# A change to a kernel

A Trainium2 kernel in raw Bass. Each change is traced through the code before it is run; then its result is given, and at the end why.

## The inputs

From the reference program:

~~~python
D_MODEL = 2048
BATCH = 1
SEQ = 256
DEPTH = 1
Q_BLOCK = 128
ROPE_THETA = 10000.0
NORM_EPS = 1e-6
MLA_HEADS = 8
MLA_NOPE_DIM = 128
MLA_ROPE_DIM = 64
MLA_V_DIM = 128
MLA_Q_LORA = 512
MLA_KV_LORA = 256
MLA_OUT = MLA_HEADS * MLA_V_DIM
DIFF_HEADS = 4
DIFF_HEAD_DIM = 128
DIFF_V_DIM = 2 * DIFF_HEAD_DIM
DIFF_W = DIFF_HEADS * 2 * DIFF_HEAD_DIM
DIFF_OUT = DIFF_HEADS * DIFF_V_DIM
MIX_WIDTH = MLA_OUT + DIFF_OUT
IN_SPLITS = (MLA_Q_LORA, MLA_KV_LORA, MLA_ROPE_DIM, DIFF_W, DIFF_W, DIFF_W)
IN_WIDTH = sum(IN_SPLITS)
MEM_TOKENS = 256
X_HEADS = 4
X_HEAD_DIM = 128
X_WIDTH = X_HEADS * X_HEAD_DIM
FFN_HIDDEN = int(math.ceil(8 * D_MODEL / 3 / 256) * 256)
PLE_DIM = 256
HEAD_DIM = 128
ATTN_HEADS = 8
RET_HEADS = 8
ATTN_WIDTH = ATTN_HEADS * HEAD_DIM
RET_WIDTH = RET_HEADS * HEAD_DIM
MIX_WIDTH_2 = ATTN_WIDTH + RET_WIDTH
IN_COLS = 3 * ATTN_WIDTH + 4 * RET_WIDTH
D_FF = -(-(8 * D_MODEL) // (3 * 256)) * 256
MOBA_BLOCK = 256
MOBA_TOPK = 3
MOBA_Q_CHUNK = 32
def setup_inputs(seed=0):
    out = dict(first_inputs(seed))
    for name, value in second_inputs(seed + 1).items():
        if name != "x":
            out[name + "_2"] = value
    return out
def setup_inputs(seed=0):
    import zlib
    import numpy as np
    out = dict(_drawn_inputs(seed))
    spreads = {}
    factors = {'g_q_lat': 8.0,
     'g_kv_lat': 8.0,
     'g_diff_sub': 3.783,
     'g_xattn': 8.0,
     'g_mem': 8.0,
     'g_ffn': 3.384,
     'q_norm_2': 8.0,
     'k_norm_2': 8.0,
     'g_ret_2': 2.997,
     'g_ple_2': 22.25,
     'b_ple_gate_2': 200.0}
    for name, (base, spread) in spreads.items():
        noise = np.random.default_rng([zlib.crc32(name.encode()), seed]).standard_normal(out[name].shape)
        drawn = base * np.exp(spread * noise) if base else spread * noise
        out[name] = __import__('jax').numpy.asarray(drawn.astype(out[name].dtype))
    for name, factor in factors.items():
        out[name] = (out[name] * factor).astype(out[name].dtype)
    return out
~~~

## The kernel

This version passes the check below. Parts that the changes do not touch are left out, as marked.

~~~python
from contextlib import ExitStack, contextmanager
import numpy as np
import concourse.bass as bass
from concourse import mybir
F32 = mybir.dt.float32
F32R = mybir.dt.float32r
I32 = mybir.dt.int32
ALU = mybir.AluOpType
ACT = mybir.ActivationFunctionType
AX = mybir.AxisListType
P = 128
T = 256
TT = T // P
D = 2048
KC = D // P
CB = 4
NB = CB * P
UK = 2
UE = UK * NB
RING = 4
MLA_H, NOPE, ROPE, Q_LAT, KV_LAT = 8, 128, 64, 512, 256
DIFF_H = 4
# ... lines 23 to 26 left out
GROUPS = (4, 4, 3)
# ... lines 28 to 32 left out
BCOLS = CB * T
# ... lines 34 to 53 left out
U_RES = D // NB * (KC // UK)
U_XO = D // NB * (CB // UK)
U_MLP = 2 * sum(GROUPS) * (KC // UK) + sum(D // NB * g * CB // UK for g in GROUPS)
U_IN2 = 14 * (KC // UK)
U_PLE = D // NB * (PLE // P // UK)
# ... lines 59 to 65 stand in the diff
    def __init__(self):
        self.fixed, self.per, self.turn = 0, 0, None
    def add(self, n=1):
        self.fixed += n
        return self.value()
# ... lines 71 to 75 left out
def turns(engine, n, counts):
# ... lines 77 to 81 left out
    for tally, per in counts.items():
        assert tally.fixed - start[tally] == per, (tally.fixed - start[tally], per)
        tally.fixed += (n - 1) * per
        tally.turn = None
FIRST_JOBS = [("diff", h) for h in range(DIFF_H)] + [("mla", h) for h in range(MLA_H)]
CROSS_JOBS = [("cross", h) for h in range(X_H)]
# ... lines 88 to 93 stand in the diff
KEPT = ("diff", "ret")
SPLIT = ("mla", "cross", "moba")
def outputs_at(n0, n_jobs, step):
    return [n for n in range(n0, n0 + n_jobs) if n - n0 + (1 if JOBS[n][0] == "ret" else 3) == step]
def two_blocks(nc: bass.Bass, stream, x_in, vectors, consts, tables, positions, out):
    with ExitStack() as ctx:
        def sb(name, shape, dt=F32):
            return ctx.enter_context(nc.sbuf_tensor(name, shape, dt))
        def sem(name):
            return ctx.enter_context(nc.semaphore(name))
# ... lines 104 to 107 left out
        norm_hi = sb("norm_hi", [P, KC * T], F32R)
        norm_lo = sb("norm_lo", [P, KC * T], F32R)
        mix_hi = sb("mix_hi", [P, KC * T], F32R)
        mix_lo = sb("mix_lo", [P, KC * T], F32R)
        heads = sb("heads", [P, 14 * BCOLS])
        tmp_a = sb("tmp_a", [P, BCOLS])
        tmp_b = sb("tmp_b", [P, BCOLS])
        tmp_c = sb("tmp_c", [P, BCOLS])
# ... lines 116 to 120 left out
        r_main = sb("r_main", [P, T + TT])
# ... lines 122 to 127 left out
        acc = ctx.enter_context(nc.psum_tensor("acc", [P, 2, BCOLS], F32))
        pt = ctx.enter_context(nc.psum_tensor("pt", [P, 2, 2 * T], F32))
        po = ctx.enter_context(nc.psum_tensor("po", [P, 2, 2 * T], F32))
        raw_landed = [sem(f"raw_landed{i}") for i in range(RING)]
# ... lines 132 to 137 left out
        raw_read = sem("raw_read")
        w_used = sem("w_used")
        block_taken = sem("block_taken")
        rows_ready = sem("rows_ready")
        squares_ready = sem("squares_ready")
        tile_squares = sem("tile_squares")
        sums_ready = sem("sums_ready")
# ... lines 145 to 148 left out
        hi_ready = sem("hi_ready")
# ... lines 150 to 153 left out
        heads_ready = sem("heads_ready")
        scores_done = sem("scores_done")
        nmax_ready = sem("nmax_ready")
        exp_ready = sem("exp_ready")
# ... lines 158 to 168 left out
        def chunks(t, first, n=CB):
            return t[:, first * T:(first + n) * T]
        def block_of(t, b):
            return t[:, bass.ds(b * BCOLS, BCOLS)]
# ... lines 173 to 184 left out
        DQ, DK, DV, QN, QR, KN, MV, KR = 0, 8, 16, 24, 32, 36, 44, 52
        XK, XV, XQ = 0, 4, 8
        AQ, AK, AV, RQ, RK, RV, RG = 0, 8, 16, 24, 32, 40, 48
        PP = 0
        NU = KC // UK
        NBD = D // NB
# ... lines 191 to 193 left out
        def _(sp):
            def load(r, slot):
                sp.dma_start(raw[:, slot, :], stream[bass.ds(r, 1)].rearrange("o p n -> (o p) n"))\
                    .then_inc(raw_landed[slot], 16)
            def load_x(b):
                sp.dma_start(block_of(x, b), block_of(x_in, b)).then_inc(x_landed[b], 16)
# ... lines 200 to 205 left out
            with sp.Fori(0, RAWS // RING - 1) as i:
                for s in range(RING):
                    sp.wait_ge(raw_read, i * RING + (s + 1))
                    load(i * RING + (RING + s), s)
            for r in range(RAWS // RING * RING, RAWS):
                sp.wait_ge(raw_read, r - RING + 1)
                load(r, r % RING)
            for b in range(NBD):
                sp.wait_ge(out_ready, b + 1)
                sp.dma_start(block_of(out, b), block_of(x, b)).then_inc(out_stored, 16)
            sp.wait_ge(out_stored, 16 * NBD)
        @block.gpsimd
        def _(pool):
# ... lines 219 to 221 left out
            pool.wait_ge(heads_ready, ROTATED_FIRST)
            pool.dma_start(tab[:, :], tables).then_inc(tab_landed, 16)
        @block.tensor
        def _(pe):
            units, blocks, operands, seen, tiles, means, rotated, spreads = (Tally() for _ in range(8))
            job = [0]
            norm, mix = (norm_hi, norm_lo), (mix_hi, mix_lo)
# ... lines 229 to 232 left out
            def one_block(n_units, act, k0=0, token_major=False, need=None, mid=None, mid_at=5):
# ... lines 234 to 236 left out
                slot = (blocks.fixed - 1) % 2
                if blocks.fixed > 2:
                    pe.wait_ge(block_taken, blocks.value(2))
                for ki in range(n_units):
                    units.add()
                    s = (units.fixed - 1) % RING
                    pe.wait_ge(raw_read, unit_split())
                    if need:
                        pe.wait_ge(*need(ki))
# ... lines 246 to 267 left out
            def released(n):
                if n >= 0:
                    kind = JOBS[n][0]
                    if kind in KEPT:
                        pe.wait_ge(kept_ready, nth(n, KEPT))
                    else:
                        pe.wait_ge(head_split, nth(n, SPLIT))
            def means_read():
                if means.fixed:
                    pe.wait_ge(ms_ready, means.fixed)
            def token_sums(src, n, ready=None, bank=0, both=False):
                if bank == 0:
                    means_read()
                released(job[0] - 1)
                released(job[0] - 2)
                if ready:
                    pe.wait_ge(*ready)
                for c in range(n):
                    last = pe.matmul(po[:, bank, 0:T], ones[:, :], src[:, c * T:(c + 1) * T],
                              start=c == 0, stop=c == n - 1, skip_group_check=True)
                for t in range(TT if both else 0):
                    for c in range(n):
                        last = pe.matmul(po[:, bank, T + t:T + t + 1], src[:, c * T + t * P:c * T + (t + 1) * P],
# ... lines 291 to 298 stand in the diff
                means_read()
                if job[0]:
                    pe.wait_ge(probsT_ready, nth(transposed[0], SOFT))
            def head_sums(src, per=1):
                pe.wait_ge(tile_squares, tiles.add())
                transposed_read()
                for h in range(4):
                    for t in range(TT):
                        for c in range(per):
                            at = (h * per + c) * T + t * P
                            last = pe.matmul(pt[:, 0, h * TT + t:h * TT + t + 1], src[:, at:at + P], ones[:, 0:1],
                                             start=h == 0 and t == 0 and c == 0, stop=c == per - 1,
                                             skip_group_check=True)
                last.then_inc(sums_done, 1)
                means.add()
            def spread():
                pe.wait_ge(inverse_ready, spreads.add())
                transposed_read()
                for h in range(4):
                    for t in range(TT):
                        at = h % 2 * T + t * P
# ... lines 320 to 334 left out
            def mlp(need):
                for g, n in enumerate(GROUPS):
# ... lines 337 to 343 left out
                    operands.add(n)
                    nd = n * CB // UK
                    with turns(pe, NBD // 2, {units: 2 * nd, blocks: 2}):
                        for _ in range(2):
# ... lines 348 to 354 stand in the diff
                    else:
                        pe.wait_ge(exp_ready, nth(n - 2, SOFT))
                if kind == "ret":
                    for kk in range(TT):
# ... lines 359 to 364 left out
                for comp in range(2 if kind == "diff" else 1):
                    parts = {"diff": [(DQ + 2 * h + comp, DK + 2 * h + comp)],
                             "mla": [(QN + h, KN + h), (QR + h // 2, KR + h % 2)],
                             "cross": [(XQ + h, XK + h)], "moba": [(AQ + h, AK + h)]}[kind]
                    for t in range(TT):
                        width = (t + 1) * P if kind == "moba" else T
                        for i, (q, k) in enumerate(parts):
                            at = (comp * TT + t) * T
# ... lines 373 to 377 left out
            def transposes(n):
# ... lines 379 to 381 left out
                pe.wait_ge(probs_ready, nth(n, SOFT))
                if n >= 2 and nth(n - 2, SOFT):
                    pe.wait_ge(probsT_ready, nth(n - 2, SOFT))
                means_read()
                prob = probs[n % 3]
# ... lines 387 to 392 left out
            def values(n):
                kind, h = JOBS[n]
                if kind == "ret":
                    pe.wait_ge(decayed_ready, nth(n, ("ret",)))
                else:
                    pe.wait_ge(probsT_ready, nth(n, SOFT))
# ... lines 399 to 401 left out
                first, width, wide = {"diff": (DV, 8 * P, 2), "mla": (MV, 8 * P, 1), "cross": (XV, 4 * P, 1),
                                      "ret": (RV, 8 * P, 1), "moba": (AV, 8 * P, 1)}[kind]
                for e in range(wide):
                    for kk in range(TT):
                        q0 = kk * P if kind in ("ret", "moba") else 0
                        v = first * T + kk * width + (h * wide + e) * P
                        last = pe.matmul(po[:, n % 2, e * T + q0:(e + 1) * T], heads[:, v:v + P],
                                         prob_t[:, kk * T + q0:(kk + 1) * T], start=kk == 0 and e == 0,
# ... lines 410 to 422 stand in the diff
                    if 2 <= i < n_jobs + 2:
# ... lines 424 to 429 stand in the diff
            one_block(NU, norm, mid=tile_sums(Q_LAT // P))
            one_block(NU, norm, mid=tile_sums(KV_LAT // P, True))
# ... lines 432 to 447 stand in the diff
            pe.wait_ge(head_split, MLA_H)
            residual(NU, mix)
            one_block(NU, norm, need=operand_need(operands.fixed), mid=added_sums())
            operands.add(NBD)
            attend(len(CROSS_JOBS))
            residual(CB // UK, mix, need=lambda ki: (head_split, MLA_H + UK * (ki + 1)))
            need = operand_need(operands.fixed)
# ... lines 455 to 460 left out
            operands.add(NBD)
            for b in range(1, 5):
                one_block(NU, norm, token_major=b == 4, mid={1: lambda: head_sums(tmp_b), 3: spread})
            one_block(NU, norm, token_major=True)
# ... lines 465 to 475 stand in the diff
            residual(NU, mix, peel=True)
# ... lines 477 to 484 stand in the diff
        def _(act):
            raws, units, taken, rows, means, nmaxs = (Tally() for _ in range(6))
            job = [0]
            def take_raw():
                raws.add()
                at = raws.fixed - 1
                turn = at // RING + 1
                if raws.turn is not None:
                    turn = raws.turn * (raws.per // RING) + turn
                act.wait_ge(raw_landed[at % RING], turn * 16)
                return raw[:, at % RING, :]
            def split(n):
                for _ in range(n):
                    if units.turn is None and units.fixed == UNITS:
                        return
                    src = take_raw()
                    units.add()
                    if units.fixed > RING:
                        act.wait_ge(w_used, units.value(RING))
                    act.activation(w_hi[:, (units.fixed - 1) % RING, :], src, ACT.Copy).then_inc(w_hi_ready, 1)
            def roots(r):
                act.wait_ge(ms_ready, means.add())
# ... lines 507 to 511 left out
            def wait_taken(n=1):
                act.wait_ge(block_taken, taken.add(n))
            def wait_rows():
                act.wait_ge(rows_ready, rows.add())
            def hi_gained(src, dst, b, name, n=CB):
                for c in range(n):
# ... lines 518 to 525 stand in the diff
                    last = act.activation(tmp_b[a + half:a + 2 * half, :], tmp_a[a:a + half, :], ACT.Copy)
                last.then_inc(swap_ready, 1)
            def residual_block(b, name):
                wait_taken()
                squares(block_of(x, b))
# ... lines 531 to 539 left out
            def mlp(last_gain):
                def pair(i, first=False):
# ... lines 542 to 546 left out
                    act.activation(tmp_b[:, :], tmp_a[:, :], ACT.Sigmoid).then_inc(func_ready, 1)
# ... lines 548 to 550 left out
                    act.activation(block_of(mix_hi, i), tmp_b[:, :], ACT.Copy).then_inc(hi_ready, 1)
                for g, n in enumerate(GROUPS):
# ... lines 553 to 564 left out
                    else:
                        for b in range(NBD):
# ... lines 567 to 572 left out
                            last.then_inc(squares_ready, 1)
                            hi_gained(block_of(x, b), norm_hi, b, "g_both")
            def exps(n):
                kind, h = JOBS[n]
                if kind == "ret":
                    return
                if n >= 3 and JOBS[n - 3][0] in SOFT:
                    act.wait_ge(trans_done, nth(n - 3, SOFT))
                act.wait_ge(nmax_ready, nth(n, SOFT))
# ... lines 582 to 588 stand in the diff
            def copy_transposed(n):
                kind, h = JOBS[n]
                if kind == "ret":
                    return
                act.wait_ge(trans_done, nth(n, SOFT))
                if n >= 2:
                    act.wait_ge(head_done, n - 1)
                dst = tmp_c[:, n % 2 * 2 * T:(n % 2 + 1) * 2 * T]
# ... lines 597 to 602 left out
            def keep(n):
                kind, h = JOBS[n]
                act.wait_ge(head_done, n + 1)
                if kind == "diff":
                    act.activation(chunks(heads, DQ + 2 * h, 2), po[:, n % 2, :], ACT.Copy).then_inc(kept_ready, 1)
                elif kind == "ret":
# ... lines 609 to 620 stand in the diff
                    if at and i in at:
                        at[i]()
                job[0] += n_jobs
            def head_squares(src, dst, kept):
                act.wait_ge(kept_ready, kept)
                act.activation(dst, src, ACT.Square).then_inc(tile_squares, 1)
            def wait_scaled():
                act.wait_ge(ms_ready, means.add())
            def head_hi(first, src, wait=wait_scaled):
                wait()
                act.activation(chunks(mix_hi, first, src.shape[1] // T), src, ACT.Copy).then_inc(kept_hi_ready, 1)
# ... lines 632 to 635 left out
            def start_squares(b):
                if b:
                    act.wait_ge(sums_ready, b)
# ... lines 639 to 648 left out
            act.activation(lam[:, 2:4], lam[:, 2:4], ACT.Exp).then_inc(func_ready, 1)
# ... lines 650 to 653 left out
            act.activation(tmp_c[:, :], tmp_a[:, :], ACT.Square).then_inc(tile_squares, 1)
# ... lines 655 to 662 left out
            act.activation(tmp_c[:, 0:2 * T], tmp_a[:, 0:2 * T], ACT.Square).then_inc(tile_squares, 1)
# ... lines 664 to 666 left out
            last.then_inc(hi_ready, 1)
            split_with_root(r_kv[:, :])
            wait_taken()
            swap(P // 2)
            for _ in range(3):
# ... lines 672 to 693 stand in the diff
            residual(NU, "g_xattn")
            split_with_root(r_main[:, 0:T])
            taken.add()
            attend(len(CROSS_JOBS))
# ... lines 698 to 704 left out
            act.activation(r_main[:, :], r_main[:, :], ACT.Sqrt).then_inc(root_ready, 1)
            split(2)
            for b in range(4):
                wait_taken()
                act.activation(tmp_b[:, :], tmp_a[:, :], ACT.Square).then_inc(tile_squares, 1)
# ... lines 710 to 714 left out
                split(4)
            taken.add(2)
            split(NU)
            with turns(act, 4, {units: NU, raws: NU, taken: 1}):
# ... lines 719 to 730 stand in the diff
                4: lambda: head_squares(chunks(heads, RQ), chunks(heads, RK), ret_kept),
                5: lambda: roots(r_head[:, :]),
# ... lines 733 to 745 stand in the diff
                else:
                    split(NU)
                wait_taken()
                for c in range(CB):
# ... lines 750 to 754 left out
        def _(dve):
            (raws, units, ends, taken, his, squared, added, sums, roots_n, swaps, funcs, rows, own,
             kept_his, means) = (Tally() for _ in range(15))
            job = [0]
# ... lines 759 to 761 left out
            def next_raw():
                raws.add()
                return raw[:, (raws.fixed - 1) % RING, :]
            def split(n):
                for _ in range(n):
                    if units.turn is None and units.fixed == UNITS:
                        return
                    src = next_raw()
                    dve.wait_ge(w_hi_ready, units.add())
                    s = (units.fixed - 1) % RING
                    dve.tensor_tensor(w_lo[:, s, :], src, w_hi[:, s, :].bitcast(F32), ALU.subtract)\
                        .then_inc(raw_read, 1)
            def block_end(n_units):
                dve.wait_ge(w_used, ends.add(n_units))
                taken.add()
                return acc[:, (taken.fixed - 1) % 2, :]
            def took(ins):
                ins.then_inc(block_taken, 1)
                dve.wait_ge(block_taken, taken.value())
# ... lines 781 to 783 left out
            def take_token_major(n_units, first, width, b, r):
                src = block_end(n_units)
                for t in range(TT):
                    at = first * T + t * width + b * NB
                    last = dve.tensor_scalar(heads[:, at:at + NB], src[:, t * NB:(t + 1) * NB],
                                             r[:, T + t:T + t + 1], None, ALU.mult)
                took(last)
# ... lines 791 to 809 left out
            def scaled(ins):
                ins.then_inc(ms_ready, 1)
                dve.wait_ge(ms_ready, means.add())
# ... lines 813 to 820 left out
            def add_squares(src=tmp_a, dst=tmp_c):
                dve.wait_ge(squares_ready, squared.add())
                if added.fixed:
                    dve.wait_ge(sums_ready, added.value())
                dve.tensor_tensor(dst[:, :], dst[:, :], src[:, :], ALU.add).then_inc(sums_ready, 1)
                added.add()
            def low(dst, src, hi, done=operand_ready):
                dve.wait_ge(hi_ready, his.add())
                dve.tensor_tensor(dst, src, hi.bitcast(F32), ALU.subtract).then_inc(done, 1)
            def low_gained(src, dst, b, name, n=CB, first=0, done=operand_ready):
                dve.wait_ge(hi_ready, his.add())
                dst_hi, dst_lo = dst
                for c in range(n):
                    at = bass.ds(b * BCOLS + (first + c) * T, T)
                    last = dve.scalar_tensor_tensor(out=dst_lo[:, at], in0=src[:, c * T:(c + 1) * T],
                                                    scalar=gain(name, b * CB + c), in1=dst_hi[:, at].bitcast(F32),
                                                    op0=ALU.mult, op1=ALU.subtract)
                last.then_inc(done, 1)
            def rotate(dst, cos, sin):
# ... lines 840 to 842 left out
                dve.tensor_tensor(dst, dst, tmp_b[:, :], ALU.add).then_inc(heads_ready, 1)
            def clear_sums(*which):
                for t in which:
                    link(dve.memset(t[:, :], 0.0))
# ... lines 847 to 857 left out
            def mlp(last_gain):
                def pair(i, first=False):
# ... lines 860 to 868 left out
                    dve.tensor_tensor(tmp_b[:, :], tmp_b[:, :], tmp_a[:, :], ALU.mult).then_inc(rows_ready, 1)
                    dve.wait_ge(rows_ready, rows.add())
                    low(block_of(mix_lo, i), tmp_b[:, :], block_of(mix_hi, i))
                for g, n in enumerate(GROUPS):
# ... lines 873 to 886 left out
                    else:
                        clear_sums(tmp_c, tmp_b)
                        with turns(dve, NBD // 2, {units: 2 * nd, raws: 2 * nd, ends: 2 * nd, taken: 2, squared: 4,
                                                   added: 4, his: 2}) as i:
                            for j in range(2):
                                split(nd)
                                b = i * 2 + j
                                take_added(nd, b)
                                add_squares()
                                add_squares(tmp_d, tmp_b)
                                low_gained(block_of(x, b), (norm_hi, norm_lo), b, "g_both")
# ... lines 898 to 904 stand in the diff
                        at = raws.fixed - 1
                        dve.wait_ge(raw_landed[at % RING], 16 * (at // RING + 1))
                        decay[0] = src
                    if n >= 2:
                        dve.wait_ge(head_done, n - 1)
                    dst = tmp_c[:, n % 2 * 2 * T:(n % 2 + 1) * 2 * T]
# ... lines 911 to 914 left out
                    if h == R_H - 1:
                        dve.wait_ge(decayed_ready, R_H)
                        dve.sem_inc(raw_read, N_DECAY)
# ... lines 918 to 932 left out
            def normalise(n):
                kind, h = JOBS[n]
                if kind == "ret":
                    return
                dve.wait_ge(exp_ready, nth(n, SOFT))
                prob = probs[n % 3]
                w = 2 * TT if kind == "diff" else TT
                sum_ = rowsum[:, n % 3, :]
                link(dve.reciprocal(sum_[:, 0:w], sum_[:, 0:w]))
                if kind == "diff":
                    link(dve.tensor_scalar(sum_[:, TT:w], sum_[:, TT:w], lam[:, 0:1], None, ALU.mult))
                    for t in range(TT):
                        p2 = chunks(prob, TT + t, 1)
                        last = dve.tensor_scalar(p2, p2, sum_[:, TT + t:TT + t + 1], None, ALU.mult)
                    link(last)
                    for t in range(TT):
                        last = dve.scalar_tensor_tensor(out=chunks(prob, t, 1), in0=chunks(prob, t, 1),
                                                        scalar=sum_[:, t:t + 1], in1=chunks(prob, TT + t, 1),
                                                        op0=ALU.mult, op1=ALU.add)
                else:
                    for t in range(TT):
                        p = prob[:, t * T:t * T + ((t + 1) * P if kind == "moba" else T)]
                        last = dve.tensor_scalar(p, p, sum_[:, t:t + 1], None, ALU.mult)
                last.then_inc(probs_ready, 1)
            def split_head(n):
# ... lines 958 to 969 stand in the diff
                    if at and i in at:
                        at[i]()
                job[0] += n_jobs
            def diff_scale():
# ... lines 974 to 979 left out
            def ret_scale(half):
# ... lines 981 to 987 left out
                dve.tensor_tensor(o, o, g, ALU.mult).then_inc(rows_ready, 1)
                dve.wait_ge(rows_ready, rows.add())
            def kept_low(first, src):
                n = src.shape[1] // T
                dve.wait_ge(kept_hi_ready, kept_his.add())
                dve.tensor_tensor(chunks(mix_lo, first, n), src, chunks(mix_hi, first, n).bitcast(F32), ALU.subtract)\
                    .then_inc(operand_ready, 1)
# ... lines 995 to 1012 left out
            dve.tensor_copy(lam[:, 2:4], po[:, 1, 0:2]).then_inc(rows_ready, 1)
            dve.wait_ge(rows_ready, rows.add())
# ... lines 1015 to 1043 left out
            dve.tensor_scalar(tab[:, :], angle, PI_IN, -PI_IN, ALU.min, ALU.max).then_inc(rows_ready, 1)
# ... lines 1045 to 1059 left out
            last.then_inc(heads_ready, 1)
            split_with_norm(r_kv, KV_LAT, True)
            take_scaled(NU, tmp_a[:, :], r_main)
            rotate(chunks(heads, DQ), cos_w, sin_w)
            for b in range(1, 4):
                split(NU)
# ... lines 1066 to 1074 stand in the diff
            take_scaled(2, tmp_a[:, :], r_aux)
            rotate(chunks(heads, QR), cos_n, sin_n)
            for b in range(2):
                split(1)
                take_scaled(1, chunks(heads, KN + b * CB), r_kv)
# ... lines 1080 to 1097 stand in the diff
            take_token_major(NU, XV, 4 * P, 0, r_aux)
            residual(NU, "g_xattn")
            split_with_norm(r_main, D)
            take_scaled(NU, chunks(heads, XQ), r_main)
            attend(len(CROSS_JOBS))
# ... lines 1103 to 1107 left out
            dve.tensor_scalar(r_main[:, :], po[:, 1, 0:T + TT], 1.0 / D, None, ALU.mult).then_inc(ms_ready, 1)
# ... lines 1109 to 1111 left out
            dve.tensor_scalar(r_main[:, :], r_main[:, :], EPS, None, ALU.add).then_inc(rows_ready, 1)
            dve.wait_ge(rows_ready, rows.add())
# ... lines 1114 to 1142 left out
            with turns(dve, 2, {units: 2 * NU, raws: 2 * NU, ends: 2 * NU, taken: 2, swaps: 2, own: 2}) as i:
                for j in range(2):
                    split(NU)
                    take_scaled(NU, tmp_a[:, :], r_main)
# ... lines 1147 to 1159 stand in the diff
                7: lambda: ret_scale(0),
# ... lines 1161 to 1174 stand in the diff
                else:
                    split(NU)
                take_scaled(NU, tmp_a[:, :], r_main)
                dve.wait_ge(func_ready, funcs.add())
                link(dve.tensor_tensor(tmp_b[:, :], tmp_b[:, :], block_of(heads, b), ALU.mult))
                dve.tensor_tensor(block_of(x, b), block_of(x, b), tmp_b[:, :], ALU.add).then_inc(out_ready, 1)
            assert units.fixed == UNITS and raws.fixed == RAWS
def weight_units(w, columns=None):
    if columns is not None:
        w = w[:, columns]
    k, n = w.shape
    return w.reshape(k // P // UK, UK, P, n // NB, NB).transpose(3, 0, 2, 1, 4).reshape(-1, P, UE)
# ... lines 1187 to 1189 left out
def mlp_units(gate, up, down):
    parts, b0 = [], 0
# ... lines 1192 to 1200 left out
def decays():
    gamma = 1.0 - 2.0 ** (-5.0 - np.arange(R_H))
    rel = np.arange(T)[None, :] - np.arange(T)[:, None]
    d = np.where(rel >= 0, gamma[:, None, None] ** np.maximum(rel, 0), 0.0) * P ** -0.5
    return d.reshape(R_H // 2, 2, TT, P, T).transpose(0, 3, 1, 2, 4).reshape(R_H // 2, P, UE).astype(np.float32)
def stream_of(a):
    rope0 = Q_LAT + KV_LAT
    rope = rope0 + np.arange(ROPE)
    partner = rope0 + (np.arange(ROPE) + ROPE // 2) % ROPE
    in_cols = np.concatenate([np.arange(rope0), rope, rope, partner, partner,
                              np.arange(rope0 + ROPE, rope0 + ROPE + 3 * 1024)])
# ... lines 1212 to 1230 stand in the diff
    return THETA ** -(np.arange(0, dim, 2) / dim)
def constants():
    con = np.zeros((P, C_N), np.float32)
    con[:, C_IDENT:C_IDENT + P] = np.eye(P)
# ... lines 1235 to 1248 left out
    return np.concatenate(out, axis=1).astype(np.float32)
# ... lines 1250 to 1266 left out
~~~

## The check

Each version is built for the chip and then run in the instruction-level simulator with its race detector on. The run must end, and the outputs must be finite and agree with the reference within bounds. A version can fail by a data race, a semaphore race, a deadlock, NaN or inf, wrong values, a read of memory that it has not written, or a refusal by the build. The simulator fills memory that was never written with NaN and refuses most reads of bytes that still belong to an earlier tile. The race detector takes semaphore waits and drains, with what follows from them, as order. Queue order serves between TensorE's matmuls and transposes, except in the row-tile case below; on another engine it does not order a compute instruction's write after an earlier compute instruction's read, whatever the distance. It also counts as data races, when nothing orders them, two engines on one PSUM bank and 32-partition quadrant, reads included; two matmuls from different row tiles of one tiling mode into one bank and quadrant; and two Pool instructions in which different Q7 cores both read or both write the same 16 partitions, the cores being counted from each operand's start partition. A wait on an engine's compute instruction covers its earlier compute instructions. Most reads of SBUF or PSUM bytes last written under another tensor's name are refused, padding included.

## Change 1, to the kernel above

~~~diff
--- before.py
+++ after.py
@@ -59,7 +59,7 @@
 UNITS = U_IN + U_UQ + U_UKV + 2 * U_X + U_RES + U_X + U_XO + U_MLP + U_IN2 + U_RES + U_MLP + U_PLE + U_RES
 AT_MEM = U_IN + U_UQ + U_UKV + RING
 AT_DECAY = AT_MEM - RING + 2 * U_X + U_RES + U_X + U_XO + U_MLP + U_IN2 + RING
-AT_P = AT_DECAY - RING + U_RES + U_MLP + RING
+AT_P = AT_DECAY
 N_MEM, N_DECAY, N_P = D * T // P // UE, R_H // 2, 1
 RAWS = UNITS + N_MEM + N_DECAY + N_P
 class Tally:
@@ -88,6 +88,8 @@
 SECOND_JOBS = [("ret", h) for h in range(R_H)] + [("moba", h) for h in range(A_H)]
 JOBS = FIRST_JOBS + CROSS_JOBS + SECOND_JOBS
 SCALE = {"mla": (NOPE + ROPE) ** -0.5, "diff": P ** -0.5, "cross": P ** -0.5, "moba": P ** -0.5}
+def slot_of(n):
+    return (n + (n < len(FIRST_JOBS))) % 2
 def nth(n, kinds):
     return sum(kind in kinds for kind, _ in JOBS[:n + 1])
 SOFT = ("diff", "mla", "cross", "moba")
@@ -291,8 +293,8 @@
                                          ones[:, 0:1], start=False, stop=c == n - 1, skip_group_check=True)
                 last.then_inc(sums_done, 1)
                 means.add()
-            def added_sums(both=False):
-                return lambda: token_sums(tmp_c, CB, (sums_ready, seen.add(NBD)), both=both)
+            def added_sums(both=False, src=tmp_c):
+                return lambda: token_sums(src, CB, (sums_ready, seen.add(NBD)), both=both)
             def tile_sums(n, both=False):
                 return lambda: token_sums(tmp_c, n, (tile_squares, tiles.add()), both=both)
             def transposed_read():
@@ -348,7 +350,7 @@
                             one_block(nd, mix, need=down)
             def scores(n):
                 kind, h = JOBS[n]
-                slot = n % 2
+                slot = slot_of(n)
                 if n >= 2:
                     if JOBS[n - 2][0] == "ret":
                         pe.wait_ge(decayed_ready, nth(n - 2, ("ret",)))
@@ -410,13 +412,16 @@
                                          stop=kk == TT - 1, skip_group_check=True)
                 last.then_inc(head_done, 1)
                 job[0] = n + 1
-            def attend(n_jobs, at=None):
+            def first_scores():
+                assert slot_of(job[0]) == blocks.fixed % 2
+                pe.wait_ge(block_taken, blocks.fixed - 1)
+                pe.wait_ge(heads_ready, rotated.fixed)
+                scores(job[0])
+            def attend(n_jobs, at=None, after=None, started=False):
                 n0 = job[0]
                 pe.wait_ge(block_taken, blocks.fixed)
-                if rotated.fixed:
-                    pe.wait_ge(heads_ready, rotated.fixed)
                 for i in range(n_jobs + 3):
-                    if i < n_jobs:
+                    if started <= i < n_jobs:
                         scores(n0 + i)
                     if at and i in at:
                         at[i]()
@@ -424,6 +429,8 @@
                         transposes(n0 + i - 2)
                     for n in outputs_at(n0, n_jobs, i):
                         values(n)
+                    if after and i in after:
+                        after[i]()
             pe.wait_ge(lam_ready, 1)
             pe.matmul(po[:, 1, 0:2], ones[:, :], lam[:, 0:2], start=True, stop=True).then_inc(sums_done, 1)
             one_block(NU, norm, need=operand_need(0), mid=added_sums(True))
@@ -432,16 +439,17 @@
             one_block(NU, norm)
             one_block(NU, norm)
             one_block(NU, norm)
-            one_block(NU, norm, token_major=True)
-            one_block(NU, norm, token_major=True)
             operands.add(NBD + 2)
             for _ in range(3):
                 one_block(Q_LAT // P // UK, mix, need=lambda ki: (operand_ready, NBD + 2))
             for i in range(4):
                 one_block(1, mix, k0=CB, token_major=i >= 2)
             rotated.add(ROTATED_FIRST)
-            attend(len(FIRST_JOBS), {7: lambda: head_sums(chunks(heads, DK, 8), 2), 9: spread})
-            one_block(NU, norm, need=lambda ki: (raw_read, AT_MEM + ki * UK // CB + 1), mid=added_sums(True))
+            one_block(NU, norm, token_major=True)
+            one_block(NU, norm, token_major=True, mid=first_scores, mid_at=3)
+            attend(len(FIRST_JOBS), {7: lambda: head_sums(chunks(heads, DK, 8), 2), 9: spread}, started=True)
+            one_block(NU, norm, need=lambda ki: (raw_read, AT_MEM + ki * UK // CB + 1),
+                      mid=added_sums(True, chunks(heads, DV)))
             one_block(NU, norm, token_major=True)
             operands.add(1)
             pe.wait_ge(operand_ready, operands.fixed)
@@ -465,11 +473,19 @@
             with turns(pe, 2, {units: 2 * NU, blocks: 2}):
                 one_block(NU, norm)
                 one_block(NU, norm)
-            for b in range(4):
-                one_block(NU, norm, token_major=b < 2)
             rotated.add(ROTATED_SECOND)
+            one_block(NU, norm)
+            one_block(NU, norm)
+            one_block(NU, norm, token_major=True)
+            one_block(NU, norm, token_major=True, mid=first_scores)
+            def embedding():
+                pe.wait_ge(exp_ready, nth(len(JOBS), SOFT))
+                one_block(1, norm, need=lambda ki: (raw_read, AT_P + N_MEM + N_DECAY + N_P))
+            last_step = len(SECOND_JOBS) + 2
             attend(len(SECOND_JOBS), {5: lambda: head_sums(chunks(heads, RK)), 7: spread,
-                                      9: lambda: head_sums(chunks(heads, RK + 4)), 11: spread})
+                                      9: lambda: head_sums(chunks(heads, RK + 4)), 11: spread},
+                   {last_step - 2: embedding, last_step - 1: embedding, last_step: embedding}, started=True)
+            embedding()
             operands.add(2)
             pe.wait_ge(operand_ready, operands.fixed)
             pe.wait_ge(head_split, nth(len(JOBS), SPLIT))
@@ -477,8 +493,6 @@
             need = operand_need(operands.fixed)
             operands.add(NBD)
             mlp(need)
-            for _ in range(NBD):
-                one_block(1, mix, need=lambda ki: (raw_read, AT_P + N_MEM + N_DECAY + N_P))
             residual(NU, norm, need=operand_need(operands.fixed), mid=added_sums())
             assert units.fixed == UNITS
         @block.scalar
@@ -518,8 +532,8 @@
                     last = act.activation(dst[:, bass.ds(b * BCOLS + c * T, T)], src[:, c * T:(c + 1) * T], ACT.Copy,
                                           scale=gain(name, b * CB + c))
                 last.then_inc(hi_ready, 1)
-            def squares(src):
-                act.activation(tmp_a[:, :], src, ACT.Square).then_inc(squares_ready, 1)
+            def squares(src, dst=tmp_a[:, :]):
+                act.activation(dst, src, ACT.Square).then_inc(squares_ready, 1)
             def swap(half):
                 for a in range(0, P, 2 * half):
                     act.activation(tmp_b[a:a + half, :], tmp_a[a + half:a + 2 * half, :], ACT.Copy)
@@ -582,7 +596,7 @@
                 prob = probs[n % 3]
                 for i in range(2 * TT if kind == "diff" else TT):
                     width = (i + 1) * P if kind == "moba" else T
-                    last = act.activation(prob[:, i * T:i * T + width], acc[:, n % 2, i * T:i * T + width], ACT.Exp,
+                    last = act.activation(prob[:, i * T:i * T + width], acc[:, slot_of(n), i * T:i * T + width], ACT.Exp,
                                           bias=nmax[:, n % 3, i:i + 1], scale=SCALE[kind],
                                           accum_out=rowsum[:, n % 3, i:i + 1])
                 last.then_inc(exp_ready, 1)
@@ -609,12 +623,12 @@
                     act.activation(chunks(heads, RQ + h, 1), po[:, n % 2, 0:T], ACT.Copy).then_inc(kept_ready, 1)
                 else:
                     act.activation(chunks(mix_hi, h, 1), po[:, n % 2, 0:T], ACT.Copy).then_inc(hi_ready, 1)
-            def attend(n_jobs, at=None):
+            def attend(n_jobs, at=None, started=False):
                 n0 = job[0]
                 for i in range(n_jobs + 3):
                     if 2 <= i < n_jobs + 2:
                         copy_transposed(n0 + i - 2)
-                    if i < n_jobs:
+                    if started <= i < n_jobs:
                         exps(n0 + i)
                     for n in outputs_at(n0, n_jobs, i):
                         keep(n)
@@ -672,22 +686,30 @@
                 split(NU)
                 wait_taken()
                 swap(P // 2)
-            split(2 * NU + 4)
-            taken.add(4)
+            split(4)
+            taken.add(2)
             split(2)
             wait_taken()
             swap(ROPE // 2)
+            split(4 + NU)
+            taken.add(6)
             split(4)
-            taken.add(4)
+            exps(0)
+            split(4)
+            def memory(m):
+                src = take_raw()
+                if m == 0:
+                    wait_rows()
+                else:
+                    act.wait_ge(sums_ready, NBD + m)
+                squares(src, chunks(heads, DV + CB))
+                hi_gained(src, norm_hi, m, "g_mem")
             attend(len(FIRST_JOBS), {
                 6: lambda: head_squares(chunks(heads, DQ, 8), chunks(heads, DK, 8), DIFF_H),
                 7: lambda: roots(r_head[:, :]),
-                10: lambda: head_hi(8, chunks(heads, DQ, 8))})
-            for m in range(N_MEM):
-                src = take_raw()
-                wait_rows()
-                squares(src)
-                hi_gained(src, norm_hi, m, "g_mem")
+                10: lambda: head_hi(8, chunks(heads, DQ, 8)),
+                11: lambda: memory(0), 12: lambda: memory(1), 13: lambda: memory(2), 14: lambda: memory(3)},
+                   started=True)
             split_with_root(r_aux[:, :])
             taken.add(2)
             split(NU)
@@ -719,12 +741,15 @@
                 split(NU)
                 wait_taken()
                 swap(P // 2)
-            taken.add(2)
-            split(2 * NU)
             for b in range(2):
                 split(NU)
                 wait_taken()
                 act.activation(tmp_b[:, :], tmp_a[:, :], ACT.Sigmoid).then_inc(func_ready, 1)
+            split(2 * NU)
+            taken.add(2 + NBD)
+            def embedding():
+                src = take_raw()
+                act.activation(norm_hi[:, 0:2 * T], src[:, 0:2 * T], ACT.Copy).then_inc(hi_ready, 1)
             raws.add(N_DECAY)
             ret_kept = DIFF_H + 4
             attend(len(SECOND_JOBS), {
@@ -733,13 +758,11 @@
                 8: lambda: (means.add(), head_hi(8, chunks(heads, RQ), wait_rows),
                             head_squares(chunks(heads, RQ + 4), chunks(heads, RK + 4), ret_kept + 4)),
                 9: lambda: roots(r_head[:, :]),
-                12: lambda: (means.add(), head_hi(12, chunks(heads, RQ + 4), wait_rows))})
+                12: lambda: (means.add(), head_hi(12, chunks(heads, RQ + 4), wait_rows)),
+                13: embedding, 17: lambda: split(1), 18: lambda: split(1)}, started=True)
+            split(2)
             residual(NU, "g_ffn_2")
             mlp("g_ple_2")
-            src = take_raw()
-            act.activation(mix_hi[:, 0:2 * T], src[:, 0:2 * T], ACT.Copy).then_inc(hi_ready, 1)
-            split(NBD)
-            taken.add(NBD)
             for b in range(NBD):
                 if b == 0:
                     split_with_root(r_main[:, 0:T])
@@ -898,7 +921,7 @@
             def maxima(n):
                 kind, h = JOBS[n]
                 dve.wait_ge(scores_done, n + 1)
-                s = acc[:, n % 2, :]
+                s = acc[:, slot_of(n), :]
                 if kind == "ret":
                     if h % 2 == 0:
                         src = next_raw()
@@ -958,12 +981,12 @@
                 kind, h = JOBS[n]
                 if kind in SPLIT:
                     low(chunks(mix_lo, h, 1), po[:, n % 2, 0:T], chunks(mix_hi, h, 1), head_split)
-            def attend(n_jobs, at=None):
+            def attend(n_jobs, at=None, started=False):
                 n0 = job[0]
                 for i in range(n_jobs + 4):
-                    if i < n_jobs:
+                    if started <= i < n_jobs:
                         maxima(n0 + i)
-                    if 1 <= i <= n_jobs:
+                    if 1 + started <= i <= n_jobs:
                         normalise(n0 + i - 1)
                     for n in outputs_at(n0, n_jobs, i - 1):
                         split_head(n)
@@ -1066,9 +1089,6 @@
                 take_scaled(NU, tmp_a[:, :], r_main)
                 rotate(chunks(heads, DQ + b * CB), cos_w, sin_w)
             for b in range(2):
-                split(NU)
-                take_token_major(NU, DV, 8 * P, b, r_main)
-            for b in range(2):
                 split(2)
                 take_scaled(2, chunks(heads, QN + b * CB), r_aux)
             split(2)
@@ -1080,18 +1100,28 @@
             for b in range(2):
                 split(1)
                 take_token_major(1, MV, 8 * P, b, r_kv)
+            split(NU)
+            take_token_major(NU, DV, 8 * P, 0, r_main)
+            split(4)
+            maxima(0)
+            split(2)
+            normalise(0)
+            split(2)
+            take_token_major(NU, DV, 8 * P, 1, r_main)
+            mem_sums, mem_squares = chunks(heads, DV), chunks(heads, DV + CB)
+            def clear_memory_sums():
+                dve.memset(mem_sums, 0.0).then_inc(rows_ready, 1)
+                dve.wait_ge(rows_ready, rows.add())
+            def memory(m):
+                src = next_raw()
+                add_squares(mem_squares, mem_sums)
+                low_gained(src, (norm_hi, norm_lo), m, "g_mem", done=raw_read)
             attend(len(FIRST_JOBS), {
                 7: lambda: head_mean_squares(2 * P, EPS_DIFF),
                 8: lambda: head_inverses(1.0 - LAMBDA_INIT),
                 9: diff_scale,
-                11: lambda: kept_low(8, chunks(heads, DQ, 8))})
-            clear_sums(tmp_c)
-            for m in range(N_MEM):
-                dve.engine_nop().then_inc(rows_ready, 1)
-                rows.add()
-                src = next_raw()
-                add_squares()
-                low_gained(src, (norm_hi, norm_lo), m, "g_mem", done=raw_read)
+                11: lambda: (kept_low(8, chunks(heads, DQ, 8)), clear_memory_sums()),
+                12: lambda: memory(0), 13: lambda: memory(1), 14: lambda: memory(2), 15: lambda: memory(3)}, started=True)
             split_with_norm(r_aux, D, True)
             take_scaled(NU, chunks(heads, XK), r_aux)
             split(NU)
@@ -1147,13 +1177,21 @@
                     rotate(block_of(heads, i * 2 + (RQ // CB + j)), cos_n, sin_n)
             for b in range(2):
                 split(NU)
-                take_token_major(NU, RV, 8 * P, b, r_main)
-            for b in range(2):
-                split(NU)
                 take_scaled(NU, tmp_a[:, :], r_main)
                 dve.wait_ge(func_ready, funcs.add())
                 dve.tensor_tensor(chunks(heads, RG + b * CB), tmp_a[:, :], tmp_b[:, :], ALU.mult)\
                     .then_inc(heads_ready, 1)
+            split(NU)
+            take_token_major(NU, RV, 8 * P, 0, r_main)
+            split(NU)
+            maxima(job[0])
+            take_token_major(NU, RV, 8 * P, 1, r_main)
+            def embedding_low():
+                src = next_raw()
+                low(norm_lo[:, 0:2 * T], src[:, 0:2 * T], norm_hi[:, 0:2 * T], raw_read)
+            def embedding(b):
+                split(1)
+                took(dve.tensor_copy(block_of(heads, PP // CB + b), block_end(1)))
             attend(len(SECOND_JOBS), {
                 5: lambda: head_mean_squares(P, EPS),
                 6: head_inverses,
@@ -1161,14 +1199,11 @@
                 9: lambda: (kept_low(8, chunks(heads, RQ)), head_mean_squares(P, EPS)),
                 10: head_inverses,
                 11: lambda: ret_scale(1),
-                13: lambda: kept_low(12, chunks(heads, RQ + 4))})
+                13: lambda: kept_low(12, chunks(heads, RQ + 4)), 14: embedding_low,
+                17: lambda: embedding(0), 18: lambda: embedding(1), 19: lambda: embedding(2)}, started=True)
+            embedding(3)
             residual(NU, "g_ffn_2")
             mlp("g_ple_2")
-            src = next_raw()
-            low(mix_lo[:, 0:2 * T], src[:, 0:2 * T], mix_hi[:, 0:2 * T], raw_read)
-            for b in range(NBD):
-                split(1)
-                took(dve.tensor_copy(block_of(heads, b), block_end(1)))
             for b in range(NBD):
                 if b == 0:
                     split_with_norm(r_main, D)
@@ -1212,19 +1247,22 @@
     uq_cols = np.concatenate([by_head(0, MLA_H, NOPE + ROPE, 0, NOPE), by_head(0, MLA_H, NOPE + ROPE, NOPE, ROPE)])
     ukv_cols = np.concatenate([by_head(0, MLA_H, 2 * P, 0, P), by_head(0, MLA_H, 2 * P, P, P)])
     ukv = a["w_ukv"][0][:, ukv_cols]
-    parts = [weight_units(a["w_in"][0], in_cols), weight_units(a["w_uq"][0], uq_cols), weight_units(ukv),
+    w_in = weight_units(a["w_in"][0], in_cols)
+    values = len(w_in) - 2 * (KC // UK)
+    in2_cols = np.concatenate([np.arange(3 * 1024 + 2048), 6 * 1024 + np.arange(1024), 5 * 1024 + np.arange(1024)])
+    parts = [w_in[:values], weight_units(a["w_uq"][0], uq_cols), weight_units(ukv), w_in[values:],
              weight_units(a["w_xk"][0]), weight_units(a["w_xv"][0]), weight_units(a["w_out"][0]),
              weight_units(a["w_xq"][0]), weight_units(a["w_xo"][0]),
              *mlp_units(a["w_gate"][0], a["w_up"][0], a["w_down"][0]),
-             weight_units(a["w_in_2"][0]), weight_units(a["w_o_2"][0]),
+             weight_units(a["w_in_2"][0], in2_cols), weight_units(a["w_ple_proj_2"][0]), weight_units(a["w_o_2"][0]),
              *mlp_units(a["w_gate_2"][0], a["w_up_2"][0], a["w_down_2"][0]),
-             weight_units(a["w_ple_proj_2"][0]), weight_units(a["w_ple_gate_2"][0])]
+             weight_units(a["w_ple_gate_2"][0])]
     w = np.concatenate(parts)
     assert len(w) == UNITS
     mem = chunked(a["mem"][0]).reshape(P, N_MEM, UE).transpose(1, 0, 2)
     p = chunked(a["p_2"][0, 0])
     p = np.concatenate([p, p], axis=1)[None]
-    return np.concatenate([w[:AT_MEM], mem, w[AT_MEM:AT_DECAY], decays(), w[AT_DECAY:AT_P], p, w[AT_P:]])
+    return np.concatenate([w[:AT_MEM], mem, w[AT_MEM:AT_DECAY], decays(), p, w[AT_DECAY:]])
 def vectors_of(a):
     return np.concatenate([np.asarray(a[name]).reshape(n, P).T for name, n in VECTORS], axis=1)
 def frequencies(dim):
~~~

### Trace

1. Hunks in order.
   - `AT_P = AT_DECAY`: the embedding tile moves directly behind the decays in the raw ring.
   - `slot_of`: acc halves for jobs 0 to 11 are flipped.
   - `added_sums(src)`: token sums may read `heads`.
   - PE: DV blocks follow MV, RG comes before RV, the first job's scores sit inside the last block, and four embedding blocks move into and behind the second attend, reading `norm`.
   - ACT: `squares(dst)`, `memory(m)` and `embedding` join the attends; splits are regrouped.
   - DVE: `maxima` and `normalise` of the first job come early. Memory sums live in `heads` DV, embedding in `norm_lo` and `heads` PP.
   - Host: weight units are reordered to match.

2. Does the weight order match? `w_in` has 8 blocks of 512 columns, the last two being DV; `w_in[values:]` with `values = len - 16` puts them after `w_ukv`. `in2_cols` gives 5120 columns, then 6144 to 7167 (RG), then 5120 to 6143 (RV), as PE and DVE now take them. `w_ple_proj_2` precedes `w_o_2`. The orders agree.

3. Are the ACT counts equal? Old: 2·8+4+2+4 = 26. New: 4+2+(4+8)+4+4 = 26. DVE: 4+2+2+2+8+4+2+2 = 26. Taken on ACT after the rope swap: KN 2, MV 2, DV 2 = `taken.add(6)`. Second part: RV 2 plus embedding 4 = `taken.add(2 + NBD)`. Embedding splits on ACT: 1+1+2 = 4; on DVE four `split(1)`.

4. Does the assert on slots hold? Blocks up to DV1: 8+3+4 = 15, 15%2 = 1, and `slot_of(0)` = 1. DV1 itself fills half 0. Up to RV1: 15+2+4+1+4+34+14 = 74, so 0, and `slot_of(16)` = 0; RV1 fills half 1. `pe.wait_ge(block_taken, blocks.fixed - 1)` frees the other half first. Each half is two 2 KiB banks, so DVE's `maxima` on one half and PE's units on the other share no bank. Job 1 uses half 0 after attend's wait on `blocks.fixed`.

5. Can the early job deadlock in DV1? DVE takes DV0, then `split(4)`, which needs ACT's `split(4)`. With the four-unit lead implied by the `+ RING` constants, that reuses slots of DV1 units 0 to 3. PE reaches ki 3 with units already split; scores(0) waits only for 14 taken blocks and `heads_ready`, both earlier on DVE. Then ACT `exps(0)` waits for `maxima(0)`, which follows DVE's first `split(4)`; DVE's `split(2)` follows ACT's second `split(4)`. The chain runs forward.
   In RV1, DVE splits all eight before `maxima(job[0])`; PE waits for 73 taken blocks, and RV0 was taken before. `n - 2` is a cross job long finished. It closes.

6. Is the skipped first job executed exactly once? `started <= i` drops step 0. DVE's `1 + started <= i` drops normalise at step 1. Job 0 was normalised explicitly; job 16 is `ret`, for which `exps` and `normalise` return.

7. Memory in the first attend. Who still reads DV? values(3) runs at step 6. DVE's memset at step 11 follows `split_head(7)`, whose `hi_ready` follows ACT's wait for `head_done` 8. ACT's squares into DV+CB at step 11 follow `keep(8)`. So the writes come after all diff reads.
   `norm_hi` was last read in DV1, before the attend's scores, so `head_done` covers it too.

8. Do the `hi_ready` counts pair up? ACT: step 11 keep(8), memory(0); 12 keep(9), memory(1); 14 keep(11), memory(3). DVE, one step later: 12 split_head(8), memory(0); 15 split_head(11), memory(3). The order is the same.
   `sums_ready`: initial 4; memory(1) on ACT waits for 5, which DVE's memory(0) supplies at its step 12. At step 12 DVE needs exps(11), which ACT issued at step 11. At step 11 ACT's `wait_rows` waits for DVE's step 11, whose `maxima(11)` and `kept_low` depend on earlier ACT work. No cycle.
   Rows: formerly four increments and four waits, now one and one. ACT's exact prior row count is partly in omitted lines; the change keeps the balance.

9. Does PE read the memory sums in time? `seen.add(NBD)` requires all four sums. `released` waits for head_split of jobs 10 and 11 before overwriting `po`. `chunks(heads, DV)` is four chunks, sliced per chunk in `token_sums`, as `CB` asks. XK, XV and XQ land in chunks 0 to 11, away from 16 to 23.

10. The embedding tile. Raw order is units to AT_DECAY, four decays, p. ACT skips four with `raws.add(N_DECAY)` and takes p at step 13. DVE takes decays from job 16 through h = 6 and p at step 14. After `sem_inc(raw_read, N_DECAY)` at h = 7 and p's increment, raw_read = AT_P+4+4+1, exactly what PE needs. The first four projection units were split in the lead, before the decays. `hi_ready`: ACT step 13 keeps index 10 then embedding; DVE step 14 splits index 10 then embedding_low. They pair.

11. The embedding blocks at steps 16, 17, 18 and after. Block 75 goes to half 0; `exp_ready` for all jobs means scores have been consumed. ACT's split at 17 needs the use of unit 75, issued after step 16. DVE's embedding(0) at 17 needs that split and takes the block. Block 77 waits for 75 taken, available at DVE step 17. DVE's steps end at 19, where embedding(2) uses ACT's trailing `split(2)`. No loop.
   The copies write `heads` chunks 0 to 15, AQ and AK; the block's own completion follows all scores on PE. AV, at 16, is untouched. ACT's later write of `norm_hi` in the residual waits for block 79.

12. Does the ring offset of one, now present through residual and MLP, break `take_raw` in turns? Per-turn raw counts are 16, 12, 8 or 4, all multiples of RING, and `at % RING` uses the running offset. SP's loop counts only `raw_read`. It holds. `unit_split` is omitted; equal AT_DECAY and AT_P give a consistent sum if it tests both constants.

13. Dropped `heads_ready` wait in `attend`: the first and second attends have it in `first_scores`; for cross it was already satisfied, and its operands come through `block_taken`. RG's increments now precede the second wait.

14. Aliases: the buffers behind `probs` are omitted. The early exps(0) follows `maxima(0)`, which follows DVE's last rotate and its own semaphore waits; a tmp buffer would be free. Whether the MLP touches `heads` chunks 0 to 15 is also omitted, and its printed lines use tmp_a, tmp_b and mix only.

15. No fault follows from the printed lines. The riskiest new access is the DV region reused for memory squares during the attend, closed by `act.wait_ge(head_done, n + 1)` in keep(8) and the `sums_ready` waits. Residual doubt rests on row counts and omitted aliases. The forecast is a pass.

Verdict before the run: it passes the check (chance of passing: 80 in 100).

### Result

The version passed the check.

## Why change 1 passed

A near version failed with a data race:

~~~text
RaceCondition: Single-core race (core 0)
READ(norm_hi) without proper synchronization with prior op WRITE(norm_hi) which is Activation instruction #179, but this READ is only synchronized with Activation instructions through #178.
Prior Instruction I-13925 : ACT Activation out=[dt.float32r@norm_hi_set:[[4096, 128], [1, 256]]] in=[dt.float32@raw_set+2048:[[4096, 128], [1, 256]], 0, dt.float32@vec_set+38:[[182, 128], [1, 1]], 0] func=ActivationFunctionType.Copy 
[cut]
~~~

From that version to this one:

~~~diff
--- before.py
+++ after.py
@@ -699,5 +699,8 @@
             def memory(m):
                 src = take_raw()
-                wait_rows()
+                if m == 0:
+                    wait_rows()
+                else:
+                    act.wait_ge(sums_ready, NBD + m)
                 squares(src, chunks(heads, DV + CB))
                 hi_gained(src, norm_hi, m, "g_mem")
@@ -1107,9 +1110,8 @@
             take_token_major(NU, DV, 8 * P, 1, r_main)
             mem_sums, mem_squares = chunks(heads, DV), chunks(heads, DV + CB)
+            def clear_memory_sums():
+                dve.memset(mem_sums, 0.0).then_inc(rows_ready, 1)
+                dve.wait_ge(rows_ready, rows.add())
             def memory(m):
-                if m == 0:
-                    clear_sums(mem_sums)
-                dve.engine_nop().then_inc(rows_ready, 1)
-                rows.add()
                 src = next_raw()
                 add_squares(mem_squares, mem_sums)
@@ -1119,6 +1121,6 @@
                 8: lambda: head_inverses(1.0 - LAMBDA_INIT),
                 9: diff_scale,
-                11: lambda: (kept_low(8, chunks(heads, DQ, 8)), memory(0)),
-                12: lambda: memory(1), 13: lambda: memory(2), 14: lambda: memory(3)}, started=True)
+                11: lambda: (kept_low(8, chunks(heads, DQ, 8)), clear_memory_sums()),
+                12: lambda: memory(0), 13: lambda: memory(1), 14: lambda: memory(2), 15: lambda: memory(3)}, started=True)
             split_with_norm(r_aux, D, True)
             take_scaled(NU, chunks(heads, XK), r_aux)
~~~

The easiest break is the shared `hi_ready` count. ACT raises it from `keep` and from `hi_gained`; DVE meets it by position through `his.add()`. At ACT step 11 `keep(8)` comes first, then `memory(0)`. DVE's `split_head` runs one step behind, so its `memory(0)` must come after `split_head(8)`, at step 12. The line `12: lambda: memory(0), 13: lambda: memory(1)` puts it there, and later steps keep the pairing.

The near version had `kept_low(8, chunks(heads, DQ, 8)), memory(0)` at DVE step 11, after `split_head(7)`. Its `low_gained` wait could then be met by `keep(8)`'s increment. Before it, `add_squares` had waited only for ACT's square. The message fits: the unsynchronised write is a Copy into the start of `norm_hi` scaled from `vec_set`, the form `hi_gained` issues. Activation #179 is that write; #178, the last one covered, is likely the square. The reader is likely `low_gained`, since the cut message does not name it.

The rule is the check's: between engines, semaphore waits and drains, with what follows from them, count as order. The positional count comes from the code. At step 11 DVE's callback now runs `kept_low` and clears the sums, and neither takes a `hi_ready` count.

On a chip. No chip run of this version is shown, and a pass in the simulator leaves that open.

The trace in hindsight. The forecast was right. Step 8 decided it: it lists ACT's `keep(8), memory(0)` against DVE's "12 split_head(8), memory(0)", exactly the pairing that the near version lacked.

Step 14 is false where it says of the MLP "its printed lines use tmp_a, tmp_b and mix only": those lines also use `tmp_c`, `tmp_d`, `x`, `norm_hi` and `norm_lo`. Step 11's "unit 75" is a slip as well: the split at step 17 needs the use of block 75's one unit, which is not the 75th weight unit.

Steps 12 and 14 rested partly on left-out lines (`unit_split`, the buffers behind `probs`, the MLP body), and step 8 left ACT's prior row count open. The pass settles these doubts for the simulator.

To carry over. When work that raises a shared counting semaphore is moved into a software pipeline whose consumer runs a step behind, list the increments and the waits in order, step by step, and shift the consumer's part by the same lag.
